# A change to a kernel

A Trainium2 kernel in raw Bass. Each change is traced through the code before it is run; then its result is given, and at the end why.

## The inputs

From the reference program:

~~~python
D_MODEL = 1024
BATCH = 1
SEQ = 1024
DEPTH = 2
DEC_BATCH = 8
DEC_SEQ = 1
PAST_LEN = 256
PAGE_SIZE = 128
HEAD_DIM = 64
A_HEADS = (D_MODEL // 2) // HEAD_DIM
A_WIDTH = A_HEADS * HEAD_DIM
IDX_HEADS = 8
IDX_DIM = 64
TOPK_MAX = 256
Q_BLOCK = 128
B_GDIM = 64
B_GROUPS = (D_MODEL // 2) // B_GDIM
B_WIDTH = B_GROUPS * B_GDIM
CHUNK = 128
C_HDIM = 64
C_HEADS = D_MODEL // C_HDIM
DECAY_LORA = 64
AAA_LORA = 64
MV_LORA = 32
N_EVEN = (DEPTH + 1) // 2
N_ODD = DEPTH // 2
N_VRES = max(N_ODD - 1, 0)
ALPHA = (2 * DEPTH) ** 0.25
BETA = (8 * DEPTH) ** -0.25
LN_EPS = 1e-5
GN_EPS = 64e-5
EVEN_SIZES = (A_WIDTH, A_WIDTH, A_WIDTH, IDX_HEADS * IDX_DIM, IDX_DIM, IDX_HEADS, A_WIDTH, B_WIDTH, B_WIDTH, B_WIDTH)
EVEN_IN = sum(EVEN_SIZES)
EVEN_SPLIT = tuple(sum(EVEN_SIZES[: i + 1]) for i in range(len(EVEN_SIZES) - 1))
kernel_name = "dsa_gmlp_rwkv7_deepnorm_hybrid_step"
F32 = jnp.float32
~~~

The reference program's inputs, by name, type and shape:

~~~text
x_prompt: float32 [1, 1024, 1024]
x_sample: float32 [8, 1, 1024]
cache_k: float32 [1, 20, 128, 8, 64]
cache_v: float32 [1, 20, 128, 8, 64]
cache_idx_k: float32 [1, 20, 128, 64]
state_wkv: float32 [1, 8, 16, 64, 64]
state_shift: float32 [1, 8, 1024]
page_table: int32 [8, 2]
ln_g: float32 [2, 1024]
ln_b: float32 [2, 1024]
e_w_in: float32 [1, 1024, 4168]
e_w_out: float32 [1, 1024, 1024]
b_ws: float32 [1, 8, 128, 128]
b_bs: float32 [1, 8, 128]
b_ln_g: float32 [1, 512]
b_ln_b: float32 [1, 512]
c_mu: float32 [1, 6, 1024]
c_w_in: float32 [1, 4, 1024, 1024]
c_w0: float32 [1, 1024]
c_w1: float32 [1, 1024, 64]
c_w2: float32 [1, 64, 1024]
c_a0: float32 [1, 1024]
c_a1: float32 [1, 1024, 64]
c_a2: float32 [1, 64, 1024]
c_v0: float32 [0, 1024]
c_v1: float32 [0, 1024, 32]
c_v2: float32 [0, 32, 1024]
c_kk: float32 [1, 1024]
c_ka: float32 [1, 1024]
c_rk: float32 [1, 16, 64]
c_lnx_g: float32 [1, 1024]
c_lnx_b: float32 [1, 1024]
c_w_out: float32 [1, 1024, 1024]
~~~

## The kernel

This version passes the check below. Parts that the changes do not touch are left out, as marked.

~~~python
from contextlib import ExitStack, contextmanager
import numpy as np
import concourse.bass as bass
from concourse import mybir
F32 = mybir.dt.float32
BF16 = mybir.dt.bfloat16
I32 = mybir.dt.int32
ALU = mybir.AluOpType
ACT = mybir.ActivationFunctionType
AX = mybir.AxisListType
P = 128
D = 1024
KD = D // P
T = 1024
NT = T // P
# ... lines 16 to 19 left out
AW = H * HD
# ... lines 21 to 32 left out
    def __call__(self, ins, wait=True):
# ... lines 34 to 47 left out
    def __call__(self, ins, wait=True):
# ... lines 49 to 112 left out
        link_v, filled, scored, logits, back, row_done = (sem(n) for n in ("link", "filled", "scored", "logits", "back", "row_done"))
# ... lines 114 to 318 left out
def phase_index(nc, g, xT, qT, kz, qs, score, score_s, ident, w, x_tail, room):
    with ExitStack() as c:
# ... lines 321 to 439 left out
        def blocks(kind, n):
# ... lines 441 to 443 left out
            ct, half = n // 2, n % 2
            cols = slice(half * AW, (half + 1) * AW)
# ... lines 446 to 449 left out
            return [s[:, 4 * half + j, ct * P:(ct + 1) * P] for j in range(4)], d
# ... lines 451 to 597 left out
def phase_attend(nc, g, qT, kz, qs, score, go, room):
    with ExitStack() as c:
# ... lines 600 to 611 left out
        ps_s = c.enter_context(nc.psum_tensor("at_pss", [P, RING_S, AW], F32))
# ... lines 613 to 798 left out
class SampleAttend:
# ... lines 800 to 812 left out
            sem(f"sb_{n}") for n in ("link", "shifted", "exped", "probs", "tr", "pT_d", "pvd", "picked_d", "back", "done"))
# ... lines 814 to 821 left out
    def pages(self, sp, part):
        if part == 0:
            sp.wait_ge(self.pt_in, 16)
        npool = self.g["cache_v"].shape[0]
        for b in (2 * part, 2 * part + 1):
# ... lines 827 to 832 left out
    def logits(self, dve, part):
        nc, lrow, mx = self.nc, self.lrow, self.mx
        if part == 0:
            self.link = Chain(dve, self.link_v)
        link = self.link
        if part == 0:
# ... lines 839 to 845 left out
        nc, lrow, den, link = self.nc, self.lrow, self.den, self.link
# ... lines 847 to 892 left out
RING = 3
def phase_gate_out(nc, g, score_s, lrow, x_of, room, res, spare, go, low):
    with ExitStack() as c:
# ... lines 896 to 917 left out
        ps_x = c.enter_context(nc.psum_tensor("go_psx", [P, AW], F32))
        ps_s = c.enter_context(nc.psum_tensor("go_pss", [P, AW], F32))
# ... lines 920 to 928 left out
        part, sel = spare, sb("sel", [P, DB])
        part_d, sel_d, sum_mm = sem("part_d"), sem("sel_d"), sem("sum_mm")
        alibi = low[0:DB, 7 * D:7 * D + H * SKEYS].rearrange("b (h k) -> b h k", h=H)
        side = SampleAttend(nc, g, score_s, lrow, sb, sem, ident, ps_s, ps_x, alibi, own, spot[:, RING * AW:(RING + 1) * AW])
# ... lines 933 to 937 left out
        def _(sp):
# ... lines 939 to 947 left out
            def store(t):
                sp.wait_ge(y_d, t + 1)
                sp.dma_start(tok(g["x1"], t), y(t)).then_inc(stored[t % 2], 16)
            side.loads(sp)
# ... lines 952 to 958 left out
            for s in range(1, NT + 4):
                if RING <= s + 2 <= LAST:
                    load_uvg(s + 2)
                if s <= 4:
                    side.pages(sp, s - 1)
# ... lines 964 to 969 left out
                if s >= 4:
                    store(s - 4)
                    if s - 1 <= LAST:
                        load_res(s - 1)
            store(LAST)
# ... lines 975 to 978 left out
        def _(pe):
# ... lines 980 to 995 left out
            def transpose_own():
                pe.wait_ge(side.done, 1)
                pe.wait_ge(srcT_d, LAST)
                for j in range(4):
                    last = nc.tensor.transpose(ps_t[1 - LAST % 2][:, j * P:j * P + DB], side.ga[:, j * P:(j + 1) * P], ident[0:DB, 0:DB])
                last.then_inc(own_tr, 1)
            def project(t, hf):
# ... lines 1003 to 1005 left out
                elif t == LAST:
# ... lines 1007 to 1027 left out
            for s in range(NT + 3):
# ... lines 1029 to 1034 left out
                if s == 5:
                    side.turn(pe)
                if s == 6:
                    side.values(pe)
                if s == NT:
                    pe.wait_ge(gated, NT)
                    side.add_heads(pe)
# ... lines 1042 to 1047 left out
                elif 3 <= s <= LAST:
# ... lines 1049 to 1051 left out
            for n, bank in enumerate((ps_x, ps_s)):
                last = nc.tensor.matmul(bank[0:DB, :], sel[:], part[:, n * AW:(n + 1) * AW], start=True, stop=True)
            last.then_inc(sum_mm, 1)
        @block.scalar
        def _(act):
# ... lines 1057 to 1066 left out
            for s in range(NT + 4):
# ... lines 1068 to 1073 left out
                if s == LAST + 3:
                    act.wait_ge(mm, LAST + 1)
                    nc.scalar.copy(part, ps_m[LAST % 2][:]).then_inc(part_d, 1)
# ... lines 1077 to 1081 left out
                if s == 4:
                    side.scalar(act)
# ... lines 1084 to 1109 left out
        def _(dve):
# ... lines 1111 to 1140 left out
            def finish(t):
# ... lines 1142 to 1146 left out
                for half in range(2):
                    cs = slice(half * AW, (half + 1) * AW)
                    link(nc.vector.scalar_tensor_tensor(y(t)[:, cs], slot(res, t)[:, cs], ALPHA, (ps_x, ps_s)[half][0:m] if t == LAST else ps_m[k][0:m, cs], ALU.mult, ALU.add))
                    link(nc.vector.bn_stats(st[0:m, half], y(t)[:, cs]))
# ... lines 1151 to 1165 left out
            for s in range(NT + 4):
                if s <= LAST:
                    normalise(s)
                if s == NT - 1:
                    side.own_heads(dve)
                if 1 <= s <= LAST + 1:
                    gate(s - 1)
                if s == LAST + 1:
                    side.gate(dve)
                if s >= 3:
                    finish(s - 3)
                if s in (2, 3):
                    side.logits(dve, s - 2)
                if s == 4:
                    side.shares(dve)
                if s == 5:
                    side.own_value(dve)
# ... lines 1183 to 1187 left out
CHUNKS = T // CL
# ... lines 1189 to 1192 left out
QP = PAIRS // 2
# ... lines 1194 to 1196 left out
GROUPS = 2
QUADS = CHUNKS // QP
BLOCKS = GROUPS * QUADS
HOPS = BLOCKS * QP
DEEP = 3
BIG = 13 * QP * QP * CL
def half(h):
    return slice(h * CL, (h + 1) * CL)
class Shared:
    def __init__(self, nc, c, ident, low):
# ... lines 1207 to 1217 left out
        self.wo = [self.w[:, 0], self.big[:, 0:4 * one].rearrange("p (k n) -> p k n", k=KD)]
        self.src = self.big[:, 4 * one:13 * one].rearrange("p (t d) -> p t d", t=NT + 1)
        self.S = self.w[:, 1].rearrange("p k n -> p (k n)").rearrange("p (v k) -> p v k", v=HD)
# ... lines 1221 to 1224 left out
    def by_channel(self, g, name, m):
        gr, qd = divmod(m, QUADS)
        return g[name].rearrange("(p q) t -> q p t", q=P)[:, gr * QP:(gr + 1) * QP, qd * QP * CL:(qd + 1) * QP * CL].rearrange("q p (c t) -> q p c t", t=CL)
    def decays(self, nc, m):
        gr, qd = divmod(m, QUADS)
        return nc.gpsimd.tensor_tensor(self.DRA[:, self.slot(m), 0], self.eye[:].unsqueeze(1).unsqueeze(1).broadcast_to([P, QP, QP, CL]),
                                       self.pcs[:, gr * QP:(gr + 1) * QP, qd * QP:(qd + 1) * QP].unsqueeze(3).broadcast_to([P, QP, QP, CL]), ALU.mult)
def phase_rwkv_in(nc, g, sh):
    with ExitStack() as c:
        sb = lambda n, s, d=F32: c.enter_context(nc.sbuf_tensor(f"ri_{n}", s, d))
        sem = phase_semaphores(nc, c, "ri_")
        ident, smp, pcs, w, big = sh.ident, sh.smp, sh.pcs, sh.w, sh.big
        low, N = sh.low, PIECES[0][1]
# ... lines 1238 to 1261 left out
        after = xT[:].rearrange("p k t -> p (k t)")
# ... lines 1263 to 1311 left out
        def _(sp):
# ... lines 1313 to 1317 left out
            for i, n in enumerate(("c_w2", "c_a2")):
                sp.dma_start(w2[half(i)], g[n]).then_inc(ws_in, 16)
# ... lines 1320 to 1337 left out
            for h in range(2):
                sp.dma_start(sh.eye[half(h)], g["c_ident"][half(h), half(h)]).then_inc(eye_in, 16)
            sp.dma_start(sh.mb[:], g["c_mb"]).then_inc(eye_in, 16)
# ... lines 1341 to 1398 left out
            def load_blocks(bt):
                if bt:
                    sp.wait_ge(sub_v, bt * SUB)
                for b in range(2):
                    for h in range(2):
                        sp.dma_start(Nb[half(h), b], of_half(M4, bt, h, slice(b * BLK, (b + 1) * BLK))).then_inc(nb_in, 16)
            def store_inverse(bt):
                sp.wait_ge(sub_v, (bt + 1) * SUB)
                for b in range(2):
                    for h in range(2):
                        sp.dma_start(of_half(T4, bt, h, slice(b * BLK, (b + 1) * BLK)), Db[half(h), b]).then_inc(D_out, 16)
# ... lines 1410 to 1437 left out
            def load_first_keys():
                sp.wait_ge(Dt_d, 2)
                sp.wait_ge(D_out, 160)
                for m in range(2):
                    for name, buf in (("B", sh.B), ("K", sh.K)):
                        sp.dma_start(buf[:, m], sh.by_channel(g, name, m)).then_inc(first_in, 16)
            def load_first_reads():
                for k in range(4):
                    sp.wait_ge(v_out[k], 16 * stores_before(NVG, k))
                for k, name in ((1, "R"), (2, "A")):
                    sp.dma_start(sh.DRA[:, sh.slot(0), k], sh.by_channel(g, name, 0)).then_inc(first_in, 16)
            load_blocks(0)
            for i in range(2 * NVG):
# ... lines 1451 to 1460 left out
                elif t < NT:
# ... lines 1462 to 1511 left out
        def _(pe):
# ... lines 1513 to 1528 left out
            for q, (lo, wd) in enumerate(PIECES):
# ... lines 1530 to 1533 left out
                for kd in range(KD):
                    for j in range(2):
                        last = nc.tensor.matmul(ps[q][half(j), 0:wd], w1[:, j, kd], xm[j][:, kd, lo:lo + wd], start=(kd == 0), stop=(kd == KD - 1))
# ... lines 1537 to 1539 left out
            for u in range(ITEMS):
# ... lines 1541 to 1544 left out
                for j in range(2):
                    last = nc.tensor.matmul(ps[(2 * u + j) % NB][:, 0:wd], w2[half(j), ct * P:(ct + 1) * P], hid[half(j), lo:lo + wd], start=True, stop=True)
# ... lines 1547 to 1553 left out
            def dense(i):
# ... lines 1555 to 1564 left out
                elif i < 4:
                    pe.wait_ge(sq_d, ITEMS - 3 + i)
                elif i - 4 < NVG:
# ... lines 1568 to 1576 left out
            for x in range(ITEMS + 2):
# ... lines 1578 to 1611 left out
                if z >= 0:
# ... lines 1613 to 1616 left out
                    for k in range(PROMPT[q] // CL):
                        cc = slice(k * CL, (k + 1) * CL)
                        for h in range(2):
                            last = nc.tensor.matmul(ps_M[half(h), cc], B[half(h), z % 2, cc], A[half(h), z % 2, cc], start=True, stop=True)
# ... lines 1621 to 1630 left out
            def corner(bt, r, second):
# ... lines 1632 to 1636 left out
                elif n:
# ... lines 1638 to 1663 left out
        def _(act):
# ... lines 1665 to 1675 left out
            for q, (lo, wd) in enumerate(PIECES):
                act.wait_ge(hid_mm, q + 1)
                nc.scalar.activation(hid[half(0), lo:lo + wd], ps[q][half(0), 0:wd], ACT.Tanh).then_inc(hid_ev, 1)
                nc.scalar.activation(hid[half(1), lo:lo + wd], ps[q][half(1), 0:wd], ACT.Copy).then_inc(hid_ev, 1)
# ... lines 1680 to 1779 left out
        def _(pool):
# ... lines 1781 to 1816 left out
            for i, (a, t) in enumerate(tiles):
                if t == NT:
# ... lines 1819 to 1821 left out
                    if a == 0:
                        sh.decays(nc, 0).then_inc(first_d, 1)
# ... lines 1824 to 1835 left out
        def _(dve):
# ... lines 1837 to 1933 left out
            for i, (a, t) in enumerate(tiles):
# ... lines 1935 to 1939 left out
                elif i >= 2:
# ... lines 1941 to 1952 left out
SETS = 8
AHEAD = 6
def phase_wkv_out(nc, g, sh):
    with ExitStack() as c:
        sb = lambda n, s, d=F32: c.enter_context(nc.sbuf_tensor(f"wk_{n}", s, d))
        sem = phase_semaphores(nc, c, "wk_")
        eye, mb, pcs, DRA, Bt, Kt, KB = sh.eye, sh.mb, sh.pcs, sh.DRA, sh.B, sh.K, sh.KB
        n_t = DEEP * QP * QP * CL
        Tt = sh.low[:, 0:n_t].rearrange("p (m a b t) -> p m a b t", m=DEEP, a=QP, b=QP)
        VU = sh.low[:, n_t:3 * n_t].rearrange("p (m a h b t) -> p m a h b t", m=DEEP, a=QP, h=2, b=QP)
# ... lines 1963 to 1966 left out
        blocks = lambda at, n: arena[:, at * block4:(at + n) * block4].rearrange("p (n a b t) -> p n a b t", n=n, a=QP, b=QP)
        Gg, Ab, O, sq = blocks(0, 2), blocks(2, 2), blocks(4, 3), blocks(7, 1)[:, 0]
        X, S = sb("X", [P, 2, 2, CL]), sb("S", [P, 2, QP, CL])
        SP = sb("SP", [P, QP, CL])
        z = sb("z", [P, 2, QP, QP, CL])
        stat = sb("stat", [P, 3, 16])
        fin = sb("fin", [P, 2, QP, CL])
        xu = c.enter_context(nc.psum_tensor("wk_xu", [P, 2, AW], F32))
        ps_x, ps_u = (xu[:, :, i * P:(i + 1) * P].rearrange("p q (i d) -> p q i d", i=2) for i in range(2))
        os = c.enter_context(nc.psum_tensor("wk_os", [P, 2, 2, QP, CL], F32))
        ps_o, ps_s = [os[:, i, 0] for i in range(2)], [os[:, i, 1] for i in range(2)]
        ps_i = [c.enter_context(nc.psum_tensor(f"wk_i{i}", [P, 2, AW], F32)) for i in range(2)]
        wo_in = sem("wo_in")
        bk_in = [sem(f"bk_in{i}") for i in range(2)]
        ra_in, t_in, v_in, g_in = ([sem(f"{n}{i}") for i in range(3)] for n in ("ra_in", "t_in", "v_in", "g_in"))
        dec_d, i_mm, i_kb, i_r = sem("dec_d"), sem("i_mm"), sem("i_kb"), sem("i_r")
        av_mm, x_mm, rs_mm, u_mm, s_mm, o_mm = sem("av_mm"), [sem(f"x_mm{q}") for q in range(2)], sem("rs_mm"), sem("u_mm"), sem("s_mm"), sem("o_mm")
        X_d, U_d, S_d, O_d, state_zero = sem("X_d"), sem("U_d"), sem("S_d"), sem("O_d"), sem("state_zero")
        SP_d, fin_mm, fin_d = sem("SP_d"), sem("fin_mm"), sem("fin_d")
        mean_d, xc_d, sq_d, var_d, std_d, rstd_d, yn_d, yg_d, z_d = (sem(n) for n in ("mean_d", "xc_d", "sq_d", "var_d", "std_d", "rstd_d", "yn_d", "yg_d", "z_d"))
        z_out, fin_out = [sem(f"z_out{i}") for i in range(2)], sem("fin_out")
        rows_r, rows_a = rr[:].rearrange("p m a b h t -> p (m a b h t)"), ak[:].rearrange("p m a b t -> p (m a b t)")
        both = os[:].rearrange("p i o b d -> p i (o b d)")
        spare = [xu[:, 0], xu[:, 1], both[:, 0], both[:, 1]]
        lent = Lent(rows_r[:, 0:2 * D].rearrange("p (k d) -> p k d", k=2), rows_r[:, 2 * D:3 * D], rows_r[:, 3 * D:4 * D], rows_a[:, 0:D], rows_a[:, D:2 * D], arena, spare,
                    [b[:, i] for b in ps_i for i in range(2)],
                    [xu[:].rearrange("p q n -> p (q n)"), os[:].rearrange("p i o b d -> p (i o b d)")])
        out = Output(nc, g, sh, c, lent)
        block = c.enter_context(nc.Block())
        def place(j):
            m, r = divmod(j, SETS)
            return m, r % QP, 2 * (r // QP)
        def sets_at(cc):
            return [j for j in (AHEAD + 2 * cc, AHEAD + 2 * cc + 1) if j < SETS * BLOCKS]
        @block.sync
        def _(sp):
            def by_token(name, h, m):
                gr, qd = divmod(m, QUADS)
                k = (h * PAIRS + gr * QP) * CL
                return g[name][qd * QP * CL:(qd + 1) * QP * CL, k:k + QP * CL].rearrange("(c t) n -> t c n", t=CL)
            def load_bk(m):
                sp.wait_ge(i_mm, SETS * (m - 1))
                for name, buf in (("B", Bt), ("K", Kt)):
                    sp.dma_start(buf[:, m % 2], sh.by_channel(g, name, m)).then_inc(bk_in[m % 2], 16)
            def load_ra(m):
                if m >= DEEP:
                    sp.wait_ge(o_mm, QP * (m - DEEP + 1))
                for i, name in ((1, "R"), (2, "A")):
                    sp.dma_start(DRA[:, sh.slot(m), i], sh.by_channel(g, name, m)).then_inc(ra_in[m % DEEP], 16)
            def load_tv(m):
                gr, qd = divmod(m, QUADS)
                if m >= DEEP:
                    sp.wait_ge(o_mm, QP * (m - DEEP + 1))
                for h in range(2):
                    t4 = g["Tt"][h].rearrange("s (p c) t -> s p (c t)", p=PAIRS)
                    for q in range(2):
                        p0 = gr * QP + 2 * q
                        sp.dma_start(Tt[half(h ^ q), m % DEEP, 2 * q:2 * q + 2].rearrange("s p c t -> s p (c t)"),
                                     t4[:, p0:p0 + 2, qd * QP * CL:(qd + 1) * QP * CL]).then_inc(t_in[m % DEEP], 16)
                    sp.dma_start(VU[half(1 - h), m % DEEP, :, h].rearrange("t c p d -> t c (p d)"), by_token("v", h, m)).then_inc(v_in[m % DEEP], 16)
            def load_g(m):
                if m >= 2:
                    sp.wait_ge(z_d, m - 1)
                for name, buf in (("Gg", Gg), ("Ab", Ab)):
                    for h in range(2):
                        sp.dma_start(buf[half(h), m % 2].rearrange("t c p d -> t c (p d)"), by_token(name, h, m)).then_inc(g_in[m % 2], 16)
            def store(m):
                sp.wait_ge(z_d, m + 1)
                for h in range(2):
                    sp.dma_start(by_token("gated", h, m), z[half(h), m % 2].rearrange("t c p d -> t c (p d)")).then_inc(z_out[m % 2], 16)
                if m % QUADS == QUADS - 1:
                    gr = m // QUADS
# ... lines 2039 to 2079 stand in the diff
            out.load_src(sp, 3)
            for t in range(4):
                out.load_res(sp, t)
            for m in (BLOCKS - 2, BLOCKS - 1):
                store(m)
                sp.wait_ge(z_out[m % 2], 32 * BLOCKS // 2)
                for t in (2 * m - 8, 2 * m - 7):
                    out.load_src(sp, t)
            sp.wait_ge(fin_out, 32 * GROUPS)
            sp.wait_ge(wo_in, 16 * 8)
            out.finish_sync(sp)
        @block.tensor
        def _(pe):
            def mm(out, lhsT, rhs, start, stop):
                return nc.tensor.matmul(out, lhsT, rhs, start=start, stop=stop, skip_group_check=True)
            def chunk_products(j):
                m, p, k0 = place(j)
                if j % SETS == 0:
                    if m >= 2:
                        pe.wait_ge(bk_in[m % 2], 32 * (m // 2))
                    if m:
                        pe.wait_ge(ra_in[m % DEEP], 32 * (m // DEEP + (m % DEEP > 0)))
                        pe.wait_ge(dec_d, m)
                if j >= 2:
                    pe.wait_ge(i_kb, j - 1)
                    pe.wait_ge(i_r, 3 * (j - 1))
                for e in range(2):
                    k = k0 + e
                    for h in range(2):
                        mm(ps_i[j % 2][half(h), h, e * 192:e * 192 + 2 * CL], Bt[half(h), m % 2, p, k], DRA[half(h), sh.slot(m), 0:2, p, k], True, True)
                    for h in range(2):
                        last = mm(ps_i[j % 2][half(1 - h), h, e * 192:(e + 1) * 192], Kt[half(h), m % 2, p, k], DRA[half(h), sh.slot(m), :, p, k], True, True)
                last.then_inc(i_mm, 1)
            def over(fn):
                for i in range(2):
                    for q in range(2):
                        for h in range(2):
                            last = fn(q, i, h, 2 * q + i)
                return last
            for j in range(AHEAD):
                chunk_products(j)
                for i in out.side.turns_at(j):
                    out.side.turn(pe, i)
            pe.wait_ge(out.side.tok_d, out.side.TURNS)
            for cc in range(HOPS):
                n, k = divmod(cc, QP)
                b2, b3, s3, st = n % 2, n % DEEP, sh.slot(n), cc % 2
                fill = sets_at(cc)
                if k in (0, 2):
                    ready = SETS * n + 4 + 2 * k
                    pe.wait_ge(i_kb, ready)
                    pe.wait_ge(i_r, 3 * ready)
                if k == 0:
                    pe.wait_ge(v_in[b3], 32 * (n // DEEP + 1))
                    if n % QUADS == 0:
                        pe.wait_ge(state_zero, n // QUADS + 1)
                if cc:
                    pe.wait_ge(U_d, 2 * cc)
                over(lambda q, i, h, p: mm(ps_x[half(h ^ q), q, i], ak[half(1 - h), b2, p, k], VU[half(1 - h), b3, k, h, p], i == 0, False)).then_inc(av_mm, 1)
                if cc:
                    pe.wait_ge(S_d, cc)
                pe.wait_ge(av_mm, cc + 1)
                for i in range(2):
                    for q in range(2):
                        p = 2 * q + i
                        for h in range(2):
                            last = mm(ps_x[half(h ^ q), q, i], DRA[half(h), s3, 2, p, k], S[half(h), st, p], False, True)
                        if i == 1:
                            last.then_inc(x_mm[q], 1)
                if cc >= 2:
                    pe.wait_ge(O_d, cc - 1)
                over(lambda q, i, h, p: mm(ps_o[st][half(h), p], DRA[half(h), s3, 1, p, k], S[half(h), st, p], p == 0, False)).then_inc(rs_mm, 1)
# ... lines 2152 to 2156 left out
                over(lambda q, i, h, p: mm(ps_u[half(h), q, i], Tt[half(h ^ q), b3, p, k], X[half(h ^ q), q, i], False, True)).then_inc(u_mm, 1)
# ... lines 2158 to 2162 left out
                over(lambda q, i, h, p: mm(ps_s[1 - st][half(h), p], KB[:, b2, p, k, h], VU[:, b3, k, h, p], p == 0, True)).then_inc(s_mm, 1)
                pe.wait_ge(rs_mm, cc + 1)
                over(lambda q, i, h, p: mm(ps_o[st][half(h), p], rr[:, b2, p, k, h], VU[:, b3, k, h, p], False, True)).then_inc(o_mm, 1)
                if k == QP - 1 and n % QUADS == QUADS - 1:
                    gr = n // QUADS
                    pe.wait_ge(S_d, cc + 1)
                    over(lambda q, i, h, p: mm(ps_s[1 - st][half(h), p], S[half(h), 1 - st, p], eye[half(h)], True, True)).then_inc(fin_mm, 1)
                    if gr + 1 < GROUPS:
                        pe.wait_ge(fin_d, gr + 1)
            def weights_kept(pe):
                pe.wait_ge(wo_in, 16 * 8)
                pe.wait_ge(U_d, 2 * HOPS)
                pe.wait_ge(X_d, 2 * HOPS)
            def banks_free(pe):
                pe.wait_ge(O_d, HOPS)
                pe.wait_ge(S_d, HOPS)
# ... lines 2179 to 2181 left out
        def _(act):
            def keep_kb(j):
                m, p, k0 = place(j)
                act.wait_ge(i_mm, j + 1)
                if m >= 2:
                    act.wait_ge(o_mm, QP * (m - 1))
# ... lines 2188 to 2194 left out
            for j in range(AHEAD):
                keep_kb(j)
                for i in out.side.turns_at(j):
                    out.side.keep(act, i)
            for cc in range(HOPS):
                n, k = divmod(cc, QP)
# ... lines 2201 to 2204 left out
                for h in range(2):
                    nc.scalar.copy(VU[half(h), n % DEEP, k, h].rearrange("t (q i) d -> t q i d", q=2), ps_u[half(h)]).then_inc(U_d, 1)
# ... lines 2207 to 2215 left out
                act.wait_ge(o_mm, cc + 1)
# ... lines 2217 to 2219 left out
                if k == QP - 1 and n % QUADS == QUADS - 1:
                    gr = n // QUADS
                    act.wait_ge(fin_mm, gr + 1)
                    nc.scalar.copy(fin[:, gr], ps_s[1 - cc % 2]).then_inc(fin_d, 1)
            root(BLOCKS - 2)
            for i in range(2):
                out.keep_turned(act, i)
            act.wait_ge(xc_d, BLOCKS)
            nc.scalar.activation(sq, O[:, (BLOCKS - 1) % 3], ACT.Square).then_inc(sq_d, 1)
            root(BLOCKS - 1)
            out.side.scalar(act)
# ... lines 2231 to 2234 left out
        def _(pool):
# ... lines 2236 to 2238 left out
            def decays(m):
                if m >= DEEP:
                    pool.wait_ge(i_mm, SETS * (m - DEEP + 1))
                sh.decays(nc, m).then_inc(dec_d, 1)
# ... lines 2243 to 2249 left out
            for n in range(BLOCKS):
                pool.wait_ge(mean_d, 2 * n + 2)
                step(nc.gpsimd.tensor_tensor(flat(O[:, n % 3]), flat(O[:, n % 3]), per(0), ALU.subtract), xc_d, n + 1)
                if n + DEEP < BLOCKS:
                    decays(n + DEEP)
                if n:
                    gate(n - 1)
            gate(BLOCKS - 1)
            out.gpsimd(pool)
        @block.vector
        def _(dve):
            def step(ins, s, value):
                ins.then_inc(s, 1)
                dve.wait_ge(s, value)
            def keep_r(j):
                m, p, k0 = place(j)
                dve.wait_ge(i_kb, j + 1)
                if m >= 2:
                    dve.wait_ge(o_mm, QP * (m - 1))
                v4 = ps_i[j % 2][:, :, 0:384].rearrange("q h (k t) -> q h k t", k=2)
                nc.vector.tensor_tensor(rr[:, m % 2, p, k0:k0 + 2].rearrange("q k h t -> q h k t"), v4[:, :, :, CL:2 * CL],
                                        mb[:, 1].unsqueeze(1).unsqueeze(1).broadcast_to([P, 2, 2, CL]), ALU.mult).then_inc(i_r, 1)
                for h in range(2):
                    x = half(1 - h)
                    nc.vector.tensor_tensor(ak[x, m % 2, p, k0:k0 + 2], v4[x, h, :, 2 * CL:3 * CL],
                                            mb[x, 0].unsqueeze(1).broadcast_to([CL, 2, CL]), ALU.mult).then_inc(i_r, 1)
            def post(n, i):
                o = O[:, n % 3]
                if i == 0:
                    dve.wait_ge(O_d, QP * (n + 1))
                    if n:
                        dve.wait_ge(xc_d, n)
                    step(nc.vector.tensor_reduce(stat[:, 0], flat(o), AX.X, ALU.add), mean_d, 2 * n + 1)
                    step(nc.vector.tensor_scalar(stat[:, 0], stat[:, 0], 1.0 / CL, None, ALU.mult), mean_d, 2 * n + 2)
                elif i == 1:
                    dve.wait_ge(sq_d, n + 1)
                    if n:
                        dve.wait_ge(std_d, n)
                    step(nc.vector.tensor_reduce(stat[:, 1], flat(sq), AX.X, ALU.add), var_d, 2 * n + 1)
                    step(nc.vector.tensor_scalar(stat[:, 1], stat[:, 1], 1.0 / CL, GN_EPS, ALU.mult, ALU.add), var_d, 2 * n + 2)
                else:
                    dve.wait_ge(std_d, n + 1)
                    step(nc.vector.reciprocal(stat[:, 2], stat[:, 2]), rstd_d, n + 1)
                    if n >= 2:
                        dve.wait_ge(z_out[n % 2], 32 * (n // 2))
                    step(nc.vector.tensor_tensor(flat(z[:, n % 2]), flat(o), per(2), ALU.mult), yn_d, n + 1)
            for j in range(AHEAD):
                keep_r(j)
            for cc in range(HOPS):
                n, k = divmod(cc, QP)
                fill = sets_at(cc)
                gr = n // QUADS
                if k == 0 and n % QUADS == 0:
                    if n:
                        dve.wait_ge(fin_mm, gr)
                    step(nc.vector.memset(S[:, cc % 2], 0.0), state_zero, gr + 1)
                    nc.vector.memset(SP[:], 0.0).then_inc(SP_d, 1)
                dve.wait_ge(SP_d, cc + 1)
                dve.wait_ge(s_mm, cc + 1)
                if cc:
                    dve.wait_ge(o_mm, cc)
                nc.vector.tensor_tensor(S[:, (cc + 1) % 2], SP[:], ps_s[1 - cc % 2], ALU.add).then_inc(S_d, 1)
                ch = cc % CHUNKS + 1
                if ch < CHUNKS:
                    dve.wait_ge(S_d, cc + 1)
                    nc.vector.tensor_tensor(SP[:], S[:, (cc + 1) % 2], pcs[:, gr * QP:(gr + 1) * QP, ch:ch + 1].broadcast_to([P, QP, CL]), ALU.mult).then_inc(SP_d, 1)
                for j in fill:
                    keep_r(j)
                if n and k == 0:
                    post(n - 1, 0)
                if n >= 2 and k == 1:
                    post(n - 2, 2)
                if n and k == 3:
                    post(n - 1, 1)
            post(BLOCKS - 2, 2)
            for i in range(3):
# ... lines 2326 to 2332 stand in the diff
    def __init__(self, nc, g, sh, c, load_src, srcT, bufs):
        self.nc, self.g, self.sh, self.load_src, self.ps = nc, g, sh, load_src, bufs.spare
        BH = self.BH
        sb = lambda n, s, d=F32: c.enter_context(nc.sbuf_tensor(f"ws_{n}", s, d))
        sem = phase_semaphores(nc, c, "ws_")
        self.vec = sb("vec", [BH, 5, HD])
        self.v, self.gate = sb("v", [BH, HD]), sb("gate", [BH, HD])
        self.par = sb("par", [BH, 4, HD])
        self.S = sh.S
        matrix = lambda ap: ap.rearrange("p (v k) -> p v k", v=HD)
        self.early, self.late = matrix(sh.low[:, 4 * D:8 * D]), matrix(bufs.arena[:, 0:4 * D])
        self.tok4 = sh.wo[0].rearrange("p k n -> p (k n)")[0:DB].rearrange("b (q d) -> b q d", q=4)
        self.tok1 = srcT.rearrange("p i k n -> p (i k n)")[0:DB, 0:D]
        self.w, self.nb, self.k2, self.t, self.sa, self.o, self.o2, self.wr = (bufs.rest[:, i * HD:(i + 1) * HD] for i in range(8))
        self.bon, self.kr, self.nbr, self.mean, self.var, self.rstd, self.nhalf = (sb(n, [BH, 1]) for n in ("bon", "kr", "nbr", "mean", "var", "rstd", "nhalf"))
        self.tr, self.tok_d = sem("tr"), sem("tok_d")
        self.c_in, self.s_in, self.vec_out, self.vec_in = (sem(n) for n in ("c_in", "s_in", "vec_out", "vec_in"))
        (self.link_v, self.half_d, self.w_d, self.S_d, self.var_d, self.rstd_d, self.z_d, self.stored) = (sem(n) for n in (
            "link", "half_d", "w_d", "S_d", "var_d", "rstd_d", "z_d", "stored"))
        self.over_v = lambda ap: ap.unsqueeze(1).broadcast_to([BH, HD, HD])
        self.over_k = lambda ap: ap.unsqueeze(2).broadcast_to([BH, HD, HD])
    def turns_at(self, j):
        return range(2 * j, min(2 * j + 2, self.TURNS))
    def turn(self, pe, i):
        q, hf = divmod(i, 2)
        if i >= 4:
            pe.wait_ge(self.tok_d, i - 3)
        for j in range(4):
            last = self.nc.tensor.transpose(self.ps[i % 4][0:DB, j * P:(j + 1) * P], self.sh.smp[:, q, hf * 4 + j], self.sh.ident[:])
        last.then_inc(self.tr, 1)
    def keep(self, act, i):
        q, hf = divmod(i, 2)
        act.wait_ge(self.tr, i + 1)
        tok = self.tok4[:, q] if q < 4 else self.tok1
        self.nc.scalar.copy(tok[:, hf * AW:(hf + 1) * AW], self.ps[i % 4][0:DB, :]).then_inc(self.tok_d, 1)
    def send(self, sp):
        sp.wait_ge(self.tok_d, self.TURNS)
        sp.dma_start(self.g["vecs"][0:4].rearrange("q b d -> b q d"), self.tok4).then_inc(self.vec_out, 16)
        sp.dma_start(self.g["vecs"][4], self.tok1).then_inc(self.vec_out, 16)
    def fetch(self, sp):
        g, heads = self.g, lambda ap: ap.rearrange("b (h d) -> (b h) d", d=HD)
        sp.wait_ge(self.vec_out, 32)
        for i in range(5):
            sp.dma_start(self.vec[:, i], heads(g["vecs"][i])).then_inc(self.vec_in, 16)
        sp.dma_start(self.v[:], heads(g["v"][T:TA])).then_inc(self.c_in, 16)
        sp.dma_start(self.gate[:], heads(g["gate_s"])).then_inc(self.c_in, 16)
        sp.dma_start(self.par[:], g["c_par"]).then_inc(self.c_in, 16)
    def load_state(self, sp):
        sp.dma_start(self.S, self.g["state_wkv"]).then_inc(self.s_in, 16)
    def give_row(self, sp):
        sp.wait_ge(self.z_d, 1)
        sp.dma_start(self.g["gated"][T:TA].rearrange("b (h d) -> (b h) d", d=HD), self.o).then_inc(self.stored, 16)
        sp.wait_ge(self.stored, 16)
        self.load_src(sp, NT)
    def give_state(self, sp):
        sp.wait_ge(self.S_d, 1)
        sp.dma_start(self.g["s_wkv"], self.S).then_inc(self.stored, 16)
        sp.wait_ge(self.stored, 32)
    def scalar(self, act):
        act.wait_ge(self.vec_in, 80)
        self.nc.scalar.activation(self.w, self.vec[:, 2], ACT.Exp, scale=DECAY).then_inc(self.w_d, 1)
    def gpsimd(self, pool, pos):
# ... lines 2395 to 2401 stand in the diff
    def vector(self, dve, pos, room_free):
        nc, over_v, over_k = self.nc, self.over_v, self.over_k
        vec, par, S, early, late = self.vec, self.par, self.S, self.early, self.late
        t, nb, k2, sa, o, o2, wr, v, gate = self.t, self.nb, self.k2, self.sa, self.o, self.o2, self.wr, self.v, self.gate
        bon, kr, nbr, mean, var, rstd = self.bon, self.kr, self.nbr, self.mean, self.var, self.rstd
        r_, k_, a_, kk_ = (vec[:, i] for i in (0, 1, 3, 4))
        ka, rk, gg, bb = (par[:, i] for i in range(4))
        if pos == 0:
            self.link = Chain(dve, self.link_v)
            link = self.link
            dve.wait_ge(self.c_in, 48)
            dve.wait_ge(self.vec_in, 80)
            link(nc.vector.tensor_scalar(t, a_, 1.0, None, ALU.subtract))
            link(nc.vector.tensor_tensor(t, t, ka, ALU.mult))
            link(nc.vector.tensor_scalar(t, t, 1.0, None, ALU.add))
            link(nc.vector.tensor_tensor(k2, k_, t, ALU.mult))
            link(nc.vector.scalar_tensor_tensor(nb, kk_, -1.0, a_, ALU.mult, ALU.mult))
            link(nc.vector.tensor_tensor(t, nb, r_, ALU.mult))
            link(nc.vector.tensor_reduce(nbr[:], t, AX.X, ALU.add))
            link(nc.vector.tensor_tensor(t, r_, k2, ALU.mult))
            link(nc.vector.tensor_reduce(kr[:], t, AX.X, ALU.add))
            link(nc.vector.tensor_tensor(t, t, rk, ALU.mult))
# ... lines 2424 to 2433 stand in the diff
            link(nc.vector.scalar_tensor_tensor(o, sa, nbr[:], o, ALU.mult, ALU.add))
            link(nc.vector.scalar_tensor_tensor(o, v[:], kr[:], o, ALU.mult, ALU.add))
            link(nc.vector.tensor_reduce(mean[:], o, AX.X, ALU.add))
            link(nc.vector.tensor_scalar(mean[:], mean[:], 1.0 / HD, None, ALU.mult))
            link(nc.vector.tensor_scalar(o, o, mean[:], None, ALU.subtract))
            link(nc.vector.tensor_tensor(o2, o, o, ALU.mult))
            link(nc.vector.tensor_reduce(var[:], o2, AX.X, ALU.add))
            nc.vector.tensor_scalar(var[:], var[:], 1.0 / HD, GN_EPS, ALU.mult, ALU.add).then_inc(self.var_d, 1)
            dve.wait_ge(self.rstd_d, 1)
            link(nc.vector.scalar_tensor_tensor(o, o, rstd[:], gg, ALU.mult, ALU.mult))
# ... lines 2444 to 2459 stand in the diff
        self.nc, self.g, self.sh = nc, g, sh
        sb = lambda n, s, d=F32: c.enter_context(nc.sbuf_tensor(f"co_{n}", s, d))
        sem = phase_semaphores(nc, c, "co_")
        self.res = sh.low[:, 0:(NT + 1) * D].rearrange("p (t d) -> p t d", t=NT + 1)
        self.srcT = sb("srcT", [P, 2, KD, P])
        self.y, self.gam, self.bet, self.part = bufs.y, bufs.gam, bufs.bet, bufs.part
        self.st, self.mv = sb("st", [P, 2, 6]), sb("mv", [P, 2])
        self.veps, self.nhalf, self.rstd = sb("veps", [P, 2]), sb("nhalf", [P, 1]), sb("rstd", [P, 2])
        self.sel = sb("sel", [P, DB])
        self.ps_t, self.ps_m = bufs.ps_t, bufs.ps_m
        self.g_in = sem("g_in")
        self.src_in, self.res_in = [sem(f"src_in{t}") for t in range(NT + 1)], [sem(f"res_in{t}") for t in range(NT + 1)]
        self.stored = [sem(f"stored{i}") for i in range(2)]
        self.tr, self.turned, self.mm, self.y_d, self.link_v, self.var_d, self.rstd_d, self.half_d = (
            sem(n) for n in ("tr", "turned", "mm", "y_d", "link", "var", "rstd_d", "half_d"))
        self.part_d, self.sel_d, self.sum_mm = sem("part_d"), sem("sel_d"), sem("sum_mm")
        self.side = SampleStep(nc, g, sh, c, self.load_src, self.srcT[:], bufs)
        self.order = [*range(SAMPLE_AT), NT, *range(SAMPLE_AT, NT)]
    def load_src(self, sp, t):
        src_d = self.g["gated"]
        if t < NT:
            sp.dma_start(self.sh.tile(t), src_d[t * P:(t + 1) * P]).then_inc(self.src_in[t], 16)
            return
        for o in range(2):
            sp.dma_start(self.sh.tile(NT)[0:DB, o * AW:(o + 1) * AW].rearrange("b (p d) -> b p d", d=CL),
                         src_d[T:TA].rearrange("b (p o d) -> o b p d", o=2, d=CL)[o]).then_inc(self.src_in[NT], 16)
    def load_res(self, sp, t):
        sp.dma_start(self.res[0:rows(t), t], self.g["x1"][t * P:t * P + rows(t)]).then_inc(self.res_in[t], 16)
    def load_scales(self, sp):
        sp.dma_start(self.gam, self.g["ln_g"][1].partition_broadcast(P)).then_inc(self.g_in, 16)
        sp.dma_start(self.bet, self.g["ln_b"][1].partition_broadcast(P)).then_inc(self.g_in, 16)
    def finish_sync(self, sp):
        g = self.g
# ... lines 2493 to 2499 stand in the diff
            sp.wait_ge(self.y_d, pos + 1)
# ... lines 2501 to 2507 stand in the diff
    def tensor(self, pe, kept, banks_free):
        nc, sh, ident = self.nc, self.sh, self.sh.ident
        def turn(pos):
            t = self.order[pos]
            m = rows(t)
            pe.wait_ge(self.src_in[t], 16 if t < NT else 32)
            for hf in range(2):
                n = 2 * pos + hf
                if n >= 4:
                    pe.wait_ge(self.turned, n - 3)
                for j in range(4):
                    kd = hf * 4 + j
                    last = nc.tensor.transpose(self.ps_t[n % 4][:, j * P:j * P + m], sh.tile(t)[0:m, kd * P:(kd + 1) * P], ident[0:m, 0:m])
                last.then_inc(self.tr, 1)
        def sums(k):
            pe.wait_ge(self.part_d, 1)
            pe.wait_ge(self.sel_d, 1)
            for n in range(2):
                nc.tensor.matmul(self.ps_m[k][0:DB, n * AW:(n + 1) * AW], self.sel[:], self.part[:, n * AW:(n + 1) * AW], start=True, stop=True).then_inc(self.sum_mm, 1)
        turn(0)
        for pos, t in enumerate(self.order):
            m, k = rows(t), pos % 2
            if pos < NT:
                turn(pos + 1)
            pe.wait_ge(self.turned, 2 * pos + 2)
            if pos == 0:
                kept(pe)
            if pos == 1:
                banks_free(pe)
            if pos >= 2:
                pe.wait_ge(self.y_d, pos - 1)
            for hf in range(2):
                for kd in range(KD):
                    if t == NT:
                        q = kd % 4
                        last = nc.tensor.matmul(self.ps_m[k][q * STRIP:(q + 1) * STRIP, hf * AW:(hf + 1) * AW], self.srcT[:, k, kd, 0:STRIP], sh.wo[hf][:, kd], start=(kd < 4), stop=(kd >= 4))
                    else:
                        last = nc.tensor.matmul(self.ps_m[k][0:m, hf * AW:(hf + 1) * AW], self.srcT[:, k, kd, 0:m],
                                                sh.wo[hf][:, kd], start=(kd == 0), stop=(kd == KD - 1))
                last.then_inc(self.mm, 1)
                if pos == SAMPLE_AT + 1 and hf == 0:
                    sums(1 - k)
    def keep_turned(self, act, pos):
        m = rows(self.order[pos])
        if pos == 0:
            act.wait_ge(self.side.vec_out, 32)
        for hf in range(2):
            n = 2 * pos + hf
            act.wait_ge(self.tr, n + 1)
            if pos >= 2:
                act.wait_ge(self.mm, 2 * pos - 2)
            self.nc.scalar.copy(self.srcT[:, pos % 2, hf * 4:hf * 4 + 4, 0:m],
                                self.ps_t[n % 4][:].rearrange("p (j n) -> p j n", j=4)[:, :, 0:m]).then_inc(self.turned, 1)
    def scalar(self, act, first):
        for pos in range(first, NT + 1):
            self.keep_turned(act, pos)
            if pos == SAMPLE_AT + 2:
                act.wait_ge(self.mm, 2 * SAMPLE_AT + 2)
                self.nc.scalar.copy(self.part, self.ps_m[SAMPLE_AT % 2]).then_inc(self.part_d, 1)
    def gpsimd(self, pool):
        nc = self.nc
        nc.gpsimd.memset(self.nhalf[:], -0.5).then_inc(self.half_d, 1)
        pool.wait_ge(self.half_d, 1)
        for pos, t in enumerate(self.order):
            m, k = rows(t), pos % 2
            self.side.gpsimd(pool, pos)
            pool.wait_ge(self.var_d, pos + 1)
            nc.gpsimd.tensor_tensor(self.rstd[0:m, k:k + 1], self.veps[0:m, k:k + 1], self.nhalf[0:m], ALU.pow).then_inc(self.rstd_d, 1)
    def vector(self, dve, room_free):
        nc, y, st, mv, rstd, veps = self.nc, self.y, self.st, self.mv, self.rstd, self.veps
        link = Chain(dve, self.link_v)
        total = [0, 0]
        nc.vector.tensor_reduce(self.sel[:], self.sh.ident[:].rearrange("p (q r) -> p r q", q=4)[:, 0:DB], AX.X, ALU.add).then_inc(self.sel_d, 1)
        for pos, t in enumerate(self.order):
            m, k = rows(t), pos % 2
            self.side.vector(dve, pos, room_free)
# ... lines 2584 to 2601 left out
class Lent:
    def __init__(self, y, gam, bet, part, rest, arena, spare, ps_t, ps_m):
        self.y, self.gam, self.bet, self.part, self.rest, self.arena, self.spare, self.ps_t, self.ps_m = y, gam, bet, part, rest, arena, spare, ps_t, ps_m
# ... lines 2605 to 2687 left out
~~~

## The check

Each version is built for the chip and then run in the instruction-level simulator with its race detector on. The run must end, and the outputs must be finite and agree with the reference within bounds. A version can fail by a data race, a semaphore race, a deadlock, NaN or inf, wrong values, a read of memory that it has not written, or a refusal by the build. The simulator fills memory that was never written with NaN and refuses most reads of bytes that still belong to an earlier tile.

## Change 1, to the kernel above

~~~diff
--- before.py
+++ after.py
@@ -2039,41 +2039,47 @@
                     sp.wait_ge(fin_d, gr + 1)
                     for h in range(2):
                         sp.dma_start(g["p_wkv"].rearrange("(p h) v k -> h v p k", h=2)[h, :, gr * QP:(gr + 1) * QP], fin[half(h), gr]).then_inc(fin_out, 16)
-            def load_last():
+            def first_sources():
                 sp.wait_ge(z_out[0], 32 * 3)
                 sp.wait_ge(o_mm, QP * (BLOCKS - 2))
                 for t in range(2):
                     out.load_src(sp, t)
-                load_g(BLOCKS - 1)
-            def load_wo(i):
+            def load_wo(i, part):
                 by_half = g["c_w_out"].rearrange("(k e o d) n -> e o d k n", e=2, o=2, d=CL)
-                for o in range(2):
-                    for e in range(2):
-                        sp.dma_start(sh.wo[i][half(e), 4 * o:4 * o + 4], by_half[e, o][:, :, i * AW:(i + 1) * AW]).then_inc(wo_in, 16)
+                o, e = divmod(part, 2)
+                sp.dma_start(sh.wo[i][half(e), 4 * o:4 * o + 4], by_half[e, o][:, :, i * AW:(i + 1) * AW]).then_inc(wo_in, 16)
             load_tv(0)
             load_ra(1)
             load_tv(1)
             load_g(0)
-            for m in range(BLOCKS):
+            for m in range(BLOCKS - 1):
                 if m + 2 < BLOCKS:
                     load_bk(m + 2)
+                    sp.wait_ge(o_mm, QP * m + 1)
                     load_ra(m + 2)
+                    sp.wait_ge(o_mm, QP * m + 2)
                     load_tv(m + 2)
                 if m == 1:
                     out.side.send(sp)
-                if m == QUADS:
+                if m == 2:
                     out.side.fetch(sp)
-                    load_wo(0)
-                if m == BLOCKS - 1:
-                    sp.wait_ge(i_mm, SETS * BLOCKS)
-                    load_wo(1)
-                    load_last()
                 if m >= 2:
                     store(m - 2)
-                if m and m < BLOCKS - 1:
+                if m:
                     load_g(m)
-            sp.wait_ge(o_mm, HOPS)
-            out.side.load_state(sp)
+                if m >= QUADS - 1:
+                    sp.wait_ge(o_mm, QP * m + 3)
+                    load_wo(0, m - QUADS + 1)
+            sp.wait_ge(i_mm, SETS * BLOCKS)
+            load_wo(1, 0)
+            first_sources()
+            load_wo(1, 1)
+            sp.wait_ge(o_mm, HOPS - 2)
+            load_wo(1, 2)
+            sp.wait_ge(o_mm, HOPS - 1)
+            load_wo(1, 3)
+            load_g(BLOCKS - 1)
+            store(BLOCKS - 3)
             sp.wait_ge(z_out[1], 32 * 3)
             out.load_src(sp, 2)
             out.load_scales(sp)
@@ -2326,7 +2332,7 @@
                 post(BLOCKS - 1, i)
             dve.wait_ge(o_mm, HOPS)
             out.vector(dve, lambda dve: dve.wait_ge(z_d, BLOCKS))
-SAMPLE_AT = 4
+SAMPLE_AT = 6
 class SampleStep:
     BH = DB * 16
     TURNS = 10
@@ -2395,7 +2401,7 @@
         nc = self.nc
         if pos == 0:
             nc.gpsimd.memset(self.nhalf[:], -0.5).then_inc(self.half_d, 1)
-        elif pos == 1:
+        elif pos == 2:
             pool.wait_ge(self.half_d, 1)
             pool.wait_ge(self.var_d, 1)
             nc.gpsimd.tensor_tensor(self.rstd[:], self.var[:], self.nhalf[:], ALU.pow).then_inc(self.rstd_d, 1)
@@ -2424,10 +2430,12 @@
             link(nc.vector.tensor_reduce(bon[:], t, AX.X, ALU.add))
             dve.wait_ge(self.w_d, 1)
             link(nc.vector.tensor_tensor(wr, self.w, r_, ALU.mult))
+        elif pos == 1:
+            link = self.link
             dve.wait_ge(self.s_in, 16)
             link(nc.vector.tensor_tensor(early, S, over_v(kk_), ALU.mult))
             link(nc.vector.tensor_reduce(sa, early, AX.X, ALU.add))
-        elif pos == 1:
+        elif pos == 2:
             link = self.link
             link(nc.vector.tensor_tensor(early, S, over_v(wr), ALU.mult))
             link(nc.vector.tensor_reduce(o, early, AX.X, ALU.add))
@@ -2444,16 +2452,16 @@
             link(nc.vector.tensor_tensor(o, o, bb, ALU.add))
             link(nc.vector.scalar_tensor_tensor(o, v[:], bon[:], o, ALU.mult, ALU.add))
             nc.vector.tensor_tensor(o, o, gate[:], ALU.mult).then_inc(self.z_d, 1)
-        elif pos == 2:
+        elif pos == 3:
             self.link(nc.vector.tensor_tensor(S, S, over_v(self.w), ALU.mult))
-        elif pos == 3:
+        elif pos == 4:
             room_free(dve)
             self.link(nc.vector.tensor_tensor(late, over_k(sa), over_v(nb), ALU.mult))
-        elif pos == 4:
+        elif pos == 5:
             self.link(nc.vector.tensor_tensor(S, S, late, ALU.add))
-        elif pos == 5:
+        elif pos == 6:
             self.link(nc.vector.tensor_tensor(late, over_k(v[:]), over_v(k2), ALU.mult))
-        elif pos == 6:
+        elif pos == 7:
             nc.vector.tensor_tensor(S, S, late, ALU.add).then_inc(self.S_d, 1)
 class Output:
     def __init__(self, nc, g, sh, c, bufs):
@@ -2493,7 +2501,7 @@
         total = [0, 0]
         for pos, t in enumerate(self.order):
             k = pos % 2
-            if pos == 1:
+            if pos == 2:
                 self.side.give_row(sp)
                 for i in range(4, NT + 1):
                     self.load_res(sp, i)
@@ -2501,7 +2509,7 @@
             dst = g["y_prompt"][t * P:(t + 1) * P] if t < NT else g["y_sample"]
             sp.dma_start(dst, self.y[0:rows(t), k]).then_inc(self.stored[k], 16)
             total[k] += 16
-            if pos == NT - 1:
+            if pos == NT:
                 self.side.give_state(sp)
         for k in range(2):
             sp.wait_ge(self.stored[k], total[k])
~~~

### Trace

1. Hunks in order.
   - Sync queue, first hunk: `load_last` becomes `first_sources` without `load_g(BLOCKS - 1)`. `load_wo` now issues one quarter per call. The block loop runs to `BLOCKS - 1`, with new `o_mm` waits before `load_ra` and `load_tv`. `fetch` moves to `m == 2`. Quarters of `wo[0]` go out from `m >= QUADS - 1`. After the loop come the `wo[1]` quarters, `load_g(7)` and `store(5)`. The pair `sp.wait_ge(o_mm, HOPS)` / `out.side.load_state(sp)` is deleted.
   - `SAMPLE_AT` 4 to 6: order of token tiles.
   - `SampleStep.gpsimd`: the power moves from pos 1 to pos 2.
   - `SampleStep.vector`: the `s_in` wait and the first two state operations move to pos 1; every later stage moves one position.
   - `finish_sync`: `give_row` at pos 2, `give_state` at pos NT.

2. Constants. T = 1024 and CL = 64 (the partition halves) give CHUNKS = 16. QP = 4 follows from wide tiles of 4 heads pairs per group, so QUADS = 4, BLOCKS = 8, HOPS = 32. `i_mm` reaches 6 in the lead-in, then 2 per hop, so 64 after the sets of hop 28. `o_mm` gains 1 per hop.

3. Can the new `o_mm` waits lock the PE out? Trip m = 0: `load_bk(2)` waits `i_mm` 8, given by the sets of hop 0; then `o_mm` 1 and 2. Hops 0 and 1 need block 0 data and, for set 8 in hop 1, block 1's B, K (first two blocks loaded in the earlier phase), R and A, issued by `load_ra(1)` before the loop. Block 2 is first wanted by set 16 at hop 5. No cycle.
   Trip m = 3: `i_mm` 32 comes at hop 12 or 13, `o_mm` 13 and 14 at hops 12 and 13. `store(1)` waits `z_d` 2, which needs `post(1, 2)` at hop 13. `load_g(3)` waits `z_d` 2. Then `o_mm` 15, and the first quarter of `wo[0]`. Blocks 4 and 5 are already loaded or in issue before hop 21 asks for set 48. It closes.
   Trip m = 6, the last: `m + 2 < BLOCKS` is false. `store(4)` waits `z_d` 5, from `post(4, 2)` at hop 25; `load_g(6)` likewise; then `o_mm` 27 and part 3. Parts run 0, 1, 2, 3 for m = 3 to 6, so all of `wo[0]` is covered.

4. After the loop: `i_mm` 64, `load_wo(1, 0)`, then `z_out[0]` 96. Stores 0, 2 and 4 were issued at m = 2, 4, 6, each 32, so 96 is reached. `o_mm` 24 has passed. Next `o_mm` 30 and 31, `load_g(7)` on `z_d` 6 (`post(5, 2)` runs at hop 29), `store(5)` on the same value, `z_out[1]` 96 from stores 1, 3, 5. Eight weight DMAs give `wo_in` 128, the constant in `sp.wait_ge(wo_in, 16 * 8)`. That tail is sound as to counts.

5. Does a `wo[0]` write meet the tokens `tok4` that lie in the same bytes? `fetch` holds `sp.wait_ge(self.vec_out, 32)` at m = 2, and the weights start at m = 3 on the same issuing queue. The full count means both sends have landed, as the Trainium skill's DMA page states for a completion semaphore. Ordered.

6. `wo[1]` covers `big[:, 0:4 * one]`. Its four quarters all follow `sp.wait_ge(i_mm, SETS * BLOCKS)`, the same guard as before. Source tiles 2 and 3 are another matter: they lie in `big` above `4 * one`, and formerly followed `o_mm` 32, whereas now only `o_mm` 31 and `z_out[1]` 96 stand before them. Hop 31 reads DRA of block 7. Where `slot(7)` lies is in left-out lines. That `first_sources` loads tiles 0 and 1 at `o_mm` 24, with blocks 6 and 7 still live, suggests that their slot is block 5's; tile 2 then shares that slot, and tile 3 would clash only if block 7 had the slot that tile 3 lies in. This stays open, as a possibility only.

7. The removed call. `load_state` is `sp.dma_start(self.S, self.g["state_wkv"]).then_inc(self.s_in, 16)`. Is it issued from anywhere after the change? The deleted line was in the sync function. The added lines of that hunk hold `load_wo`, `first_sources`, `load_g` and `store`, and no `load_state`. The lines behind the hunk are printed: `load_src(sp, 2)`, `load_scales`, `load_src(sp, 3)`, `load_res`, the two stores, the `fin_out` and `wo_in` waits, `finish_sync`. `finish_sync` can be assembled from its hunks and the printed kernel: `give_row`, `load_res`, the `y_d` wait, the output DMA, `give_state`, the last `stored` waits. None loads the state. `send`, `fetch`, `give_row` and `give_state` increment `vec_out`, `vec_in`, `c_in` and `stored`, never `s_in`.
   An unchanged left-out line could hold a second call only if the passing version already loaded the state twice, and no printed line suggests that. So nothing raises `s_in`.

8. Who waits on it? At pos 1 the vector side runs `dve.wait_ge(self.s_in, 16)` before `early = S * kk_`. At pos 0 the side needs only `c_in` 48 (three DMAs), `vec_in` 80 (five) and `w_d` 1, all of which arrive, so position 0 finishes. At position 1 VectorE stands at `s_in` 0 against 16. The wait is in-line, so nothing behind it on that queue runs.

9. Consequences followed through. `y_d` stays at 1. The sync queue stores tile 0, then at pos 1 stops at `sp.wait_ge(self.y_d, pos + 1)`, which is 2. GpSimd stops at `var_d` for position 1. The PE does positions 0 and 1, then at pos 2 holds at `pe.wait_ge(self.y_d, pos - 1)` = 1, which passes; at pos 3 it needs 2 and stops. No engine left can raise `s_in`. The program cannot end.

10. Remaining places. SAMPLE_AT = 6 gives order 0..5, 8, 6, 7. `sums` would run at pos 7, k = 1, on `ps_m[0]`; ScalarE makes `part` at pos 8 after `turn(8)`, which the PE issues at pos 7 before its matmuls, and `mm` 14 covers positions 0 to 6. Consistent. The GpSimd power at pos 2 matches the `var_d` and `rstd_d` exchange now at vector pos 2. `give_row` at pos 2 waits `z_d` 1 raised in that same position, before `y_d` 3 is needed. `give_state` at pos NT follows S_d from pos 7. None of these adds a fault.

11. Weighing. The missing state load is certain on every schedule: a wait for `s_in` 16 with no increment left in the printed code. The tile 3 overlap of step 6 rests on an unseen slot map and would come slightly earlier, but the evidence for it is thin. The forecast is a hang, with VectorE at its second output position and the other queues stopped behind it.

Verdict before the run: it deadlocks (chance of passing: 3 in 100).

### Result

The version failed with a data race.

~~~text
RaceCondition: Single-core race (core 0)
WRITE(wk_rr) without proper synchronization with prior op READ(wk_rr) which is PE instruction #5998, but this WRITE is only synchronized with PE instructions through #5957. The current op is SDMA packets on HWDGE queue of SP (qSPDynamicHW) engines 0,1,2,3,4,5,6,7,8,9,10,11,12,13,14,15 (#699 on engine 0).
Prior Instruction I-15038 :  PE Matmult wait:S[wk_rs_mm]>=32 out=[dt.float32@wk_os_set+512:[[1024, 64], [1, 64]]] in=[dt.float32@low_set+6656:[[9728, 128], [1, 64]], dt.float32@wk_rr_set+2432:[[4096, 128], [1, 64]]] start_tensor_calc=False stop_tensor_calc=True tile_size=(128, 64) tile_position=(0, 0) 
Current Instruction I-12437 :  SP DMACopy out=[dt.float32@wk_rr_set+2048:[[4096, 128], [1, 1024]]] in=[dt.float32@in_ln_g_set+1024:[[0, 128], [1, 1024]]] queue=qSPDynamicHW mode=Copy oob_is_err=True cce_op=AluOpType.bypass single_packet=False ant_dge_precooked=True  update:S[co_g_in]+=16
~~~

## Trying a fix

The current operation is `load_scales` copying `ln_g` to `gam`, elements 2048 to 3071 of `wk_rr`. The prior read, PE #5998, waits `rs_mm` 32 and reads 64 elements at 2432 = 2048 + 3*128: block 7, k = 3, so hop 31's second `ps_o` product, ending in `o_mm` 32. The sync queue has waited only for `o_mm` 31; `z_out[1]` 96 covers blocks 1, 3 and 5. Deleting `sp.wait_ge(o_mm, HOPS)` set this off. Deleting `load_state` beside it left `s_in` at 0, the hang in steps 7 to 9. A repair needs both lines after `store(BLOCKS - 3)`. That also orders tiles 2 and 3 and the `low` loads behind hop 31, and the state behind `KB`, which likely shares `sh.w[:, 1]`. A wait before `load_scales` alone would miss these.

~~~diff
--- before.py
+++ after.py
@@ -2081,4 +2081,6 @@
             load_g(BLOCKS - 1)
             store(BLOCKS - 3)
+            sp.wait_ge(o_mm, HOPS)
+            out.side.load_state(sp)
             sp.wait_ge(z_out[1], 32 * 3)
             out.load_src(sp, 2)
~~~

After `o_mm` 32 every PE read of `rr`, `DRA` and `VU` is complete, so the scales, tiles and residuals may land. `s_in` reaches 16 and position 1 can proceed. Hop 31 needs nothing issued later on the sync queue, so the wait should close no cycle. The remaining risk is the moved stages and the earlier `wo[0]` quarters, whose bytes partly depend on left-out lines; counts and printed orderings agree, so a pass is likely. Chance of passing: 87 in 100.

The patched version passed the check.

The pass confirms both restored lines together: the scale loads now follow hop 31, and `s_in` is raised. Neither line was run alone, nor the patched version on a chip. The patch cures the fault; it gives up any overlap of tile 2 with hop 31. "would miss these" is too wide: a wait before `load_scales` would still cover tile 3 and the `low` loads, which follow it. The remark on `KB` is a guess.

## Why change 1 failed

The rule comes from the message: a DMA's write must be synchronized with every earlier PE read of its bytes. Before the change `sp.wait_ge(o_mm, HOPS)` held back the state load and every DMA issued behind it, the scales included.

The second fault has its own rule: an in-line wait ends only if its semaphore reaches the count. Only `load_state` raises `s_in` in the printed code, so without its call VectorE would stand at `dve.wait_ge(self.s_in, 16)`. That hang was not run alone.

The race could also give wrong values on a chip: the Trainium skill's overview page calls unsynchronized access to the same memory a real hazard, though whether this DMA overtakes hop 31 depends on timing (not run).

The trace in hindsight. Step 7 is true in what it states but looked too narrowly. It names `load_scales` among the lines behind the hunk but searches only for `load_state`; where `load_scales` writes was never looked up. The deleted text was a wait and a call, and step 7 followed only the call. The printed `Lent(...)` line shows that `gam` and `bet` are parts of `rr`.

Step 6 had the gap, `o_mm` 31 in place of 32, but tried it only on source tiles 2 and 3 and left it open. The patched version restores `o_mm` 32 ahead of those loads.

Step 11 therefore ranked the hang first, although the sync queue issues the unordered DMA ahead of `out.finish_sync(sp)`, and no wait before it depends on `s_in`. The missing state load was read correctly; the run shows its repair only together with the wait. In step 3, "hop 12 or 13" for `i_mm` 32 should read hop 12: 6 + 2 · 13 = 32. The same step checks blocks 4 and 5 against set 48 at hop 21, but that set opens block 6; block 5 is first wanted by set 40 at hop 17.

To carry over. When a change deletes a wait, list every later operation on that queue that the wait covered and that no remaining wait orders, and check the buffers it touches, lent views such as `gam` included, against the last accesses that the wait had put before it.
